# A change to a kernel

A Trainium2 kernel in raw Bass. Each change is traced through the code before it is run; then its result is given, and at the end why.

## The inputs

From the reference program:

~~~python
D_MODEL = 1024
BATCH = 1
SEQ = 256
DEPTH = 1
N_MIXERS = 4
RMS_EPS = 1e-6
N_MOD = 6
SB_HEADS = 16
SB_HEAD_DIM = D_MODEL // SB_HEADS
SB_QBLOCK = 128
GLA_HEADS = 4
GLA_DK = D_MODEL // (2 * GLA_HEADS)
GLA_DV = D_MODEL // GLA_HEADS
GLA_GATE_RANK = 16
GLA_GATE_TAU = 16.0
GLA_CHUNK = 64
GLA_IN = 2 * GLA_HEADS * GLA_DK + 2 * GLA_HEADS * GLA_DV + GLA_GATE_RANK
CONV_WIDTH = 3
DIL_PATTERNS = ((128, 1), (512, 4), (2048, 16))
DIL_GROUPS = len(DIL_PATTERNS)
DIL_HEADS = 8
DIL_HEAD_DIM = 64
DIL_QBLOCK = 128
MOE_GROUPS = 4
MOE_PER_GROUP = 8
MOE_EXPERTS = MOE_GROUPS * MOE_PER_GROUP
MOE_TOPK = 2
MOE_D_FF = D_MODEL // 2
MOE_BLOCK = 128
N_SB = (DEPTH + 3) // N_MIXERS
N_GLA = (DEPTH + 2) // N_MIXERS
N_CONV = (DEPTH + 1) // N_MIXERS
N_DIL = DEPTH // N_MIXERS
CHUNK = 64
M_HEADS = 4
M_HEAD_DIM = D_MODEL // M_HEADS
M_WIDTH = M_HEADS * M_HEAD_DIM
CONV_K = 4
SGU_BLOCK = 128
SGU_GROUPS = 4
SGU_WIDTH = D_MODEL
SGU_GROUP_DIM = SGU_WIDTH // SGU_GROUPS
def setup_inputs(seed=0):
    out = dict(first_inputs(seed))
    for name, value in second_inputs(seed + 1).items():
        if name != "x":
            out[name + "_2"] = value
    return out
def setup_inputs(seed=0):
    import zlib
    import numpy as np
    out = dict(_drawn_inputs(seed))
    spreads = {}
    factors = {'ada_b': 3.695,
     'norm_g': 4.145,
     'moe_b_grp': 8.0,
     'moe_b_exp': 8.0,
     'mlstm_conv_b_2': 8.0,
     'mlstm_b_igate_2': 200.0,
     'mlstm_head_norm_g_2': 4.508,
     'sgu_norm_g_2': 4.004,
     'sgu_norm_b_2': 30.099,
     'ffn2_norm_g_2': 3.111}
    for name, (base, spread) in spreads.items():
        noise = np.random.default_rng([zlib.crc32(name.encode()), seed]).standard_normal(out[name].shape)
        drawn = base * np.exp(spread * noise) if base else spread * noise
        out[name] = __import__('jax').numpy.asarray(drawn.astype(out[name].dtype))
    for name, factor in factors.items():
        out[name] = (out[name] * factor).astype(out[name].dtype)
    return out
~~~

## The kernel

This version passes the check below. Parts that the changes do not touch are left out, as marked.

~~~python
from contextlib import ExitStack
import concourse.bass as bass
from concourse import mybir
FP32 = mybir.dt.float32
INT32 = mybir.dt.int32
F32R = mybir.dt.float32r
ALU = mybir.AluOpType
ACT = mybir.ActivationFunctionType
AX = mybir.AxisListType.X
P = 128
D = 1024
T = 256
NT = T // P
KD = D // P
NB = 512
# ... lines 16 to 27 left out
MH, MD = 4, 256
CONV_K = 4
SG, SGC = 4, 256
# ... lines 31 to 34 left out
HALF = SLOT // 2
PAIRS = HEADS // 2
class BankPlan:
    def __init__(self):
        self.uses, self.emptied, self.filled, self.turn = {}, [0] * 8, [0] * 8, 0
    def use(self, name, bank=None, fills=1):
        if bank is None:
            bank = self.turn % 8
            self.turn += 1
        self.uses[name] = (bank, self.emptied[bank], self.filled[bank])
        self.emptied[bank] += 1
        self.filled[bank] += fills
def plan_banks():
    plan = BankPlan()
    def transposes(j):
        for tt in range(NT):
            for half in range(2):
                plan.use(("T", j, tt, half))
    for j in range(5):
        if j < 4:
            plan.use(("ada", j))
        if j:
            plan.use(("mod", j - 1))
    transposes(0)
    for u in range(4):
        for i in range(2):
            plan.use(("qk", u, i))
    for u in range(2):
        for tt in range(NT):
            plan.use(("v", u, tt))
    for p in range(PAIRS + 2):
        if p < PAIRS:
            for h in (2 * p, 2 * p + 1):
                plan.use(("z", h), bank=h % 4, fills=2)
        if p >= 2:
            plan.use(("o", p - 2), bank=4 + p % 2, fills=0)
        if p < 6:
            plan.use(("ada", 4 + p), bank=6)
        if 1 <= p <= 6:
            plan.use(("mod", 4 + p - 1), bank=7)
    plan.turn = 0
    for u in range(2):
        for tt in range(NT):
            plan.use(("out", u, tt))
    transposes(1)
    plan.use(("router", 0))
    for kind in ("ada", "mod"):
        for j in (10, 11):
            plan.use((kind, j))
    plan.use(("router", 1))
    def ffn(n):
        plan.turn = 0
        for j in range(FF // 256):
            plan.use(("gate", n, j), bank=2 * (j % 2))
            plan.use(("up", n, j), bank=2 * (j % 2) + 1)
        for i in range(4):
            plan.use(("down", n, i), bank=4 + i)
    transposes(2)
    plan.use(("cols",))
    ffn(0)
    plan.turn = 0
    transposes(3)
    plan.use(("if",))
# ... lines 98 to 103 stand in the diff
            plan.use(("uT",))
        if u == 3:
            plan.use(("Mbc", 0))
            plan.use(("Mbc", 1))
            plan.use(("Mt",))
            plan.use(("ws",))
    for u in range(2):
        for tt in range(NT):
            plan.use(("mv", u, tt))
    for u in range(4):
        for tt in range(NT):
            plan.use(("mz", u, tt))
        plan.use(("s", u))
    for u in range(2):
        for h in (2 * u, 2 * u + 1):
            for tt in range(NT):
                plan.use(("num", h, tt))
        for tt in range(NT):
            plan.use(("mo", u, tt))
    for u in range(2):
        for tt in range(NT):
            plan.use(("mgm", u, tt))
    for tt in range(NT):
        for half in range(2):
            plan.use(("sv", tt, half))
    for u in range(2):
        for tt in range(NT):
            plan.use(("mgs", u, tt))
    transposes(4)
    for u in range(2):
        for tt in range(NT):
            plan.use(("mout", u, tt))
    transposes(5)
    ffn(1)
    return plan.uses
class Chain:
    def __init__(self, engine, sem):
        self.engine, self.sem, self.count = engine, sem, 0
    def step(self, ins):
        self.count += 1
        ins.then_inc(self.sem, 1)
        return self.count
    def link(self, ins):
        self.engine.wait_ge(self.sem, self.step(ins))
    def wait(self, count):
        self.engine.wait_ge(self.sem, count)
def build_program(nc, x_in, c_in, ada_w, ada_b, norm_g, final_g, sb_w_in, sb_w_out, moe_w_grp, moe_b_grp,
                  moe_w_exp, moe_b_exp, moe_w_gate, moe_w_up, moe_w_down, ffn1_norm_g, ffn1_w_in, ffn1_w_out,
                  mix_norm_g, w_mix_in, conv_w, conv_b, b_igate, b_fgate, head_g, sgu_g, sgu_b, sgu_w_s,
# ... lines 153 to 155 left out
    with ctx:
# ... lines 157 to 173 left out
        def area(name, offset, *sizes, dt=FP32):
            return shaped(place(name, offset, [P, *sizes], dt)[0][:], sizes)
        def sem(name):
            return ctx.enter_context(nc.semaphore(name))
        BASE = -(-nc.sbuf_base // 64) * 64
        TAIL, TAIL_END, REST, REST_END = RING_B * SLOT, RING_A * SLOT, 32792, 53192
# ... lines 180 to 185 left out
        ident = sb("ident", [P, P])
# ... lines 187 to 191 left out
        pick = sb("pick", [MH, MH, P])
# ... lines 193 to 200 left out
        gbias = sb("gbias", [P, 2 * MH])
        wif = sb("wif", [P, KD, 2 * MH])
# ... lines 203 to 238 left out
        hTh = area("hTh", TAIL + 4 * HALF, KD, T, dt=F32R)
        hTl = area("hTl", TAIL + 5 * HALF, KD, T, dt=F32R)
        assert TAIL + 6 * HALF <= TAIL_END
        actTh = area("actTh", REST, NF, T, dt=F32R)
        actTl = area("actTl", REST + 5632, NF, T, dt=F32R)
        sil = area("sil", REST + 11264, 2, NB)
        prod = area("prod", REST + 12288, 2, NB)
        mqkT = area("mqkT", REST, 2 * KD, T)
        sig_o = area("sig_o", REST, NT, D)
        sig_gm = area("sig_gm", REST + 2048, NT, D)
        conv = area("conv", REST + 4096, 2, NB)
        sdec = area("sdec", REST + 4096, 2, BLK)
        vx = area("vx", REST + 5120, NT, MH, MD + 1)
        zu = area("zu", REST + 7176, NT, D)
        wrows = area("wrows", REST + 7176, SG, P)
        zv = area("zv", REST + 9224, NT, D)
        decay = area("decay", REST + 11272, MH, BLK)
# ... lines 256 to 266 stand in the diff
        head_var = small[:, 424:432]
        cols = small[:, 0:84]
        def slot_a(n):
            s = n % RING_A
            return ring[:, s * SLOT:(s + 1) * SLOT]
        def slot_b(n):
            s = n % RING_B
            return ring[:, s * SLOT:(s + 1) * SLOT]
        bank_full = [sem(f"bank{b}_full") for b in range(8)]
        bank_free = [sem(f"bank{b}_free") for b in range(8)]
        wa_in = [sem(f"wa{s}_in") for s in range(RING_A)]
        wb_in = [sem(f"wb{s}_in") for s in range(RING_B)]
        consts = sem("consts")
        x_in_s, c_in_s, ada_b_s, rt_s, colrow_s, ws_s, if_s, gsg_s, out_s = (sem(n) for n in (
            "x_landed", "c_landed", "ada_b_landed", "router_landed", "colrows_landed", "ws_landed", "if_landed",
            "gain_sg_landed", "out_stored"))
        gain_in = [sem(f"gain_landed{i}") for i in range(8)]
        part_s = sem("ada_part")
        ada_b2_s = sem("ada_b_rest_landed")
        early_hT, oh_s = sem("early_hT_high"), sem("att_o_high")
# ... lines 287 to 293 stand in the diff
        rs_ready = sem("rs_ready")
        var_ready, inv_ready = sem("var_ready"), sem("inv_ready")
        hn_ready = sem("hn_ready")
        dve_s, act_s, pool_s = sem("dve_steps"), sem("act_steps"), sem("pool_steps")
        z_log, z_sp, z_spm, z_a, z_am, z_o = (sem(n) for n in (
            "att_log", "att_sp", "att_sp_masked", "att_a", "att_a_masked", "att_o"))
        r_diff, r_exp, r_sel, r_done = sem("rt_diff"), sem("rt_exp"), sem("rt_selected"), sem("rt_done")
        qk_s, zf_s, fl_s = sem("qk_silu"), sem("f_abs"), sem("f_log")
        lf_s, u_s, m_s, em_s = sem("logf"), sem("u_ready"), sem("m_ready"), sem("em_ready")
        d_s, dm_s = sem("decay_exp"), sem("decay_masked")
        vn_s, hg_s, gg_s, ws_m = sem("v_normed"), sem("gates_gained"), sem("gates_times"), sem("ws_masked")
        class Experts:
            def __init__(self, tag, credit):
                self.credit = credit
                self.used = sem(f"{tag}_used")
                self.sel, self.xa, self.xv, self.sg, self.h = (sem(f"{tag}_{n}") for n in (
                    "sel", "x_copied_act", "x_copied_dve", "silu", "hidden"))
                self.hT, self.y, self.acc = (sem(f"{tag}_{n}") for n in (
                    "hiddenT", "y_gated", "accumulated"))
                self.x_full, self.hT_full, self.c_full = (sem(f"{tag}_{n}") for n in (
                    "x_full", "hT_full", "combined_full"))
                self.steps = sem(f"{tag}_steps")
        main, over = Experts("moe", 0), Experts("over", RING_A)
        over_in = [sem(f"over{s}_in") for s in range(RING_A)]
# ... lines 318 to 327 left out
        def open_bank(pe, name):
            b, n, _ = uses[name]
            if n:
                pe.wait_ge(bank_free[b], n)
            return psum[:, b, :]
        def filled(ins, name):
            ins.then_inc(bank_full[uses[name][0]], 1)
        def await_full(eng, name, nth=1):
            b, _, f = uses[name]
            eng.wait_ge(bank_full[b], f + nth)
            return psum[:, b, :]
        def emptied(ins, name):
            ins.then_inc(bank_free[uses[name][0]], 1)
        def await_copied(eng, name):
            b, n, _ = uses[name]
            eng.wait_ge(bank_free[b], n + 1)
# ... lines 344 to 348 left out
        mix_cols = {"q": 0, "k": D, "v": 2 * D, "o": 3 * D, "z": 4 * D + 2 * MH,
                    "gm": 6 * D + 2 * MH, "gs": 7 * D + 2 * MH}
# ... lines 351 to 358 left out
        for n, unit in enumerate(units_b):
            first_half.append(len(halves))
            for i in range(1 if unit[0] == "down" and unit[2] == n_out - 1 else 2):
# ... lines 362 to 366 left out
                elif unit[0] == "mix" and unit[1] in ("q", "k"):
                    bank_name = ("cq", mix_units.index(unit[1:]), i)
# ... lines 369 to 435 left out
        def _(sp):
# ... lines 437 to 468 left out
            with sp.If(longest > CAP):
# ... lines 470 to 475 left out
                sp.wait_ge(x_ready, 4)
# ... lines 477 to 503 left out
        def _(pool):
            chain = Chain(pool, pool_s)
            g = nc.gpsimd
            for t, v in ((ident, 0.0), (neg_ge, -1.0), (lt, 1.0), (le, 1.0), (pick, 0.0), (strip, 0.0)):
# ... lines 508 to 513 left out
            g.affine_select(out=ident, in_=ident, compare_op=ALU.not_equal, fill=1.0, base=0,
# ... lines 515 to 521 left out
            g.affine_select(out=pick, in_=pick, compare_op=ALU.not_equal, fill=1.0, base=0,
                            pattern=[[-1, MH], [0, P]], channel_multiplier=1).then_inc(consts, 1)
# ... lines 524 to 530 left out
            pool.wait_ge(early_h, 1)
            g.tensor_tensor(out=early_half(0, ewl), in0=early_raw(0), in1=early_half(0, ewh).bitcast(FP32),
                            op=ALU.subtract).then_inc(early_l, 1)
            def diag(t):
                return t.rearrange("p (b q) -> p b q", b=3)[:, 0::2, :]
            def keep_causal(m, done):
                g.affine_select(out=m, in_=m, compare_op=ALU.is_gt, fill=0.0, base=0,
                                pattern=[[0, 2], [1, P]], channel_multiplier=-1).then_inc(done, 1)
            for p in range(PAIRS + 1):
                for i in range(2):
                    h = 2 * p + i
                    if p < PAIRS:
                        pool.wait_ge(z_sp, h + 1)
                        keep_causal(diag(att_sp[:, h % 4, :]), z_spm)
# ... lines 545 to 550 stand in the diff
                g.affine_select(out=m, in_=m, compare_op=ALU.is_ge, fill=0.0, base=0,
                                pattern=[[0, 2], [1, P]], channel_multiplier=-1).then_inc(dm_s, 1)
            pool.wait_ge(gain_in[5], 16)
            for tt in range(NT):
                for u in range(2):
                    await_copied(pool, ("mo", u, tt))
                g.tensor_tensor(out=sig_o[:, tt, :], in0=sig_o[:, tt, :], in1=gain1, op=ALU.mult).then_inc(gg_s, 1)
            for u in range(2):
                sl = slice(NB * u, NB * u + NB)
                for tt in range(NT):
                    pool.wait_ge(gg_s, tt + 1)
                    await_copied(pool, ("mgm", u, tt))
                    g.tensor_tensor(out=sig_gm[:, tt, sl], in0=sig_gm[:, tt, sl], in1=sig_o[:, tt, sl], op=ALU.mult)\
                     .then_inc(hg_s, 1)
        @block.scalar
        def _(act):
            a = nc.scalar
            chain = Chain(act, act_s)
            def row(v):
                return v.partition_broadcast(P)
# ... lines 571 to 574 left out
            act.dma_start(gain0, row(norm_g[0, 0])).then_inc(gain_in[0], 16)
            act.wait_ge(c_in_s, 16)
            a.activation(ccol[:, 1, :], ccol[:, 0, :], ACT.Silu).then_inc(c_silu, 1)
            def squares(i, tiles=range(NT)):
# ... lines 579 to 582 left out
                for tt in tiles:
                    if 1 <= i <= 3:
                        act.wait_ge(x_ready, NT * (i - 1) + tt + 1)
                    elif i:
                        await_copied(act, {4: ("down", 0, 2 * tt + 1), 5: ("mout", 1, tt), 6: ("down", 1, 2 * tt + 1)}[i])
# ... lines 588 to 596 left out
            def transposed(j):
                for half in range(2):
                    b = await_full(act, ("T", j, 0, half))
                    emptied(a.activation(hT[:, 4 * half:4 * half + 4, 0:P], by_k(b, 4), ACT.Copy),
# ... lines 601 to 603 left out
            with nc.allow_non_contiguous_dma(reason="36 router columns"):
                act.dma_start(wr[:, :, 0:GROUPS], moe_w_grp[0].rearrange("(p k) n -> p k n", k=KD)).then_inc(rt_s, 16)
                act.dma_start(wr[:, :, GROUPS:], moe_w_exp[0].rearrange("(p k) n -> p k n", k=KD)).then_inc(rt_s, 16)
                act.dma_start(wif, mixin_v[:, :, 4 * D:4 * D + 2 * MH]).then_inc(if_s, 16)
            act.dma_start(rbias[:, 0:GROUPS], row(moe_b_grp[0])).then_inc(rt_s, 16)
            act.dma_start(rbias[:, GROUPS:], row(moe_b_exp[0])).then_inc(rt_s, 16)
            act.dma_start(gbias[:, 0:MH], row(b_igate[0])).then_inc(if_s, 16)
            act.dma_start(gbias[:, MH:], row(b_fgate[0])).then_inc(if_s, 16)
# ... lines 612 to 632 left out
            act.dma_start(gain0, row(final_g)).then_inc(gain_in[2], 16)
            act.dma_start(gain1, row(norm_g[0, 1])).then_inc(gain_in[1], 16)
            for u in range(4):
                early_high(2 * u + 2)
                b = await_full(act, ("qk", u, 0))
                emptied(a.activation(qkT[:, 4 * u:4 * u + 2, :], by_k(b, 2), ACT.Copy,
# ... lines 639 to 645 left out
            for p in range(PAIRS + 2):
# ... lines 647 to 657 left out
                for g in (2 * p - 2, 2 * p - 1):
                    if 1 <= p <= PAIRS:
                        await_copied(act, ("z", g))
# ... lines 661 to 672 left out
            act.dma_start(gain1, row(ffn1_norm_g[0])).then_inc(gain_in[3], 16)
# ... lines 674 to 685 left out
            for j in (10, 11):
                b = await_full(act, ("ada", j))
                emptied(a.activation(adp[:, j % 2, :], b, ACT.Copy), ("ada", j))
                await_copied(act, ("ada", j))
                act.sem_inc(part_s, 1)
            for j in (10, 11):
                b = await_full(act, ("mod", j))
                emptied(a.activation(modb[:, 5, NB * (j % 2):NB * (j % 2) + NB], b, ACT.Copy), ("mod", j))
# ... lines 694 to 726 left out
            def high_of_hT():
                for tt in range(NT):
                    for half in range(2):
                        b = await_full(act, ("T", turn[0], tt, half))
                        a.activation(hTh[:, 4 * half:4 * half + 4, P * tt:P * tt + P], by_k(b, 4), ACT.Copy)\
# ... lines 732 to 734 left out
            def ffn(n):
                def silu(j):
# ... lines 737 to 739 left out
                    emptied(a.activation(sil[:, j % 2, :], b, ACT.Silu), ("gate", n, j))
# ... lines 741 to 744 left out
                base = at_b["in", n, 0]
                a.preload_act_table_set("silu_and_others")
                step(base)
                for j in range(n_in):
                    step(base + j + 1, lambda: silu(j), lambda: high(j - 1) if j else None)
                high(n_in - 1)
                for j in range(1, n_out):
                    step(base + n_in + j)
            squares(2)
            squares(3)
            split_to(2)
            act.dma_start(gain0, row(mix_norm_g[0])).then_inc(gain_in[4], 16)
            high_of_hT()
# ... lines 758 to 771 stand in the diff
                a.preload_act_table_set("natural_log_exp_and_others")
                act.wait_ge(zf_s, 1)
# ... lines 774 to 779 stand in the diff
                if n >= 2:
                    act.wait_ge(qk_s, n - 1)
                for f in range(2):
                    ft = 2 * n + f
                    last = a.activation(conv[:, n % 2, T * f:T * f + T], b[:, T * f:T * f + T], ACT.Identity,
                                        scale=cols[:, 48 + ft:49 + ft], bias=cols[:, 64 + ft:65 + ft])
                last.then_inc(tap_s, 1)
            def qk_silu(n):
                await_copied(act, ("cq", n // 2, n % 2))
                a.activation(mqkT[:, 2 * n:2 * n + 2, :], by_k(conv[:, n % 2, :], 2), ACT.Silu).then_inc(qk_s, 1)
            step(mix0, forget)
            for u in range(4):
                split_to(first_half[mix0 + u + 2] + 1)
                tap(2 * u)
# ... lines 794 to 797 left out
            def decays():
                for i in range(2):
                    await_copied(act, ("Mbc", i))
                    for h in (2 * i, 2 * i + 1):
                        a.activation(decay[:, h, :], decay[:, h, :], ACT.Exp, scale=-1.0).then_inc(d_s, 1)
                await_copied(act, ("Mt",))
                a.activation(small[:, 160:168], small[:, 160:168], ACT.Exp, scale=-1.0).then_inc(em_s, 1)
            def copies(name, u, dst, func, tiles=(0, 1)):
                for tt in tiles:
                    b = await_full(act, (name, u, tt))
                    emptied(a.activation(dst(tt), b, func), (name, u, tt))
            def part(t, u):
                return lambda tt: t[:, tt, NB * u:NB * u + NB]
            def spatial_weights():
                b = await_full(act, ("ws",))
                emptied(a.activation(wsT, by_k(b, 4), ACT.Copy), ("ws",))
            def v_copy(u):
                b = await_full(act, ("mv", u, 0))
                emptied(a.activation(vx[:, 0, 2 * u:2 * u + 2, 0:MD], by_k(b, 2), ACT.Copy), ("mv", u, 0))
            def heads(u):
                for h in (2 * u, 2 * u + 1):
                    for tt in range(NT):
                        b = await_full(act, ("num", h, tt))
                        a.activation(hm[:, tt, MD * h:MD * h + MD], b[:, 0:MD], ACT.Copy)
                        emptied(a.activation(small[:, 432 + 2 * h + tt:433 + 2 * h + tt], b[:, MD:MD + 1], ACT.Copy),
# ... lines 823 to 842 left out
            act.dma_start(gain1, row(final2_g)).then_inc(gain_in[7], 16)
# ... lines 844 to 854 left out
        def _(dve):
# ... lines 856 to 858 left out
            def strided(row):
                return row.rearrange("p (k q) -> p q k", k=KD)
            def plain(row):
                return row.rearrange("p (q k) -> p q k", k=KD)
            def norm(i, gain, shift=None, dst=hn, ready=None, tiles=range(NT), place_at=plain):
                for tt in tiles:
# ... lines 865 to 867 left out
                    ins = v.scalar_tensor_tensor(at_row, plain(x[:, tt, :]), rs[:, i, tt:tt + 1], plain(gain),
                                                 ALU.mult, ALU.mult)
                    if shift is not None:
                        link(ins)
                        ins = v.tensor_tensor(at_row, at_row, plain(shift), ALU.add)
                    ins.then_inc(hn_ready if ready is None else ready, 1)
            def transposed(j):
                for half in range(2):
                    b = await_full(dve, ("T", j, 1, half))
                    emptied(v.tensor_copy(hT[:, 4 * half:4 * half + 4, P:T], by_k(b, 4)), ("T", j, 1, half))
            dve.wait_ge(c_silu, 1)
            v.tensor_copy(crep, ccol[:, 1, :].unsqueeze(2).to_broadcast([P, KD, CAP])).then_inc(c_rep, 1)
            def ada_part(j):
# ... lines 881 to 883 left out
                emptied(v.tensor_copy(adp[:, j % 2, :], b), ("ada", j))
                await_copied(dve, ("ada", j))
                r = adp[0:1, j % 2, :]
                v.tensor_tensor(r, r, modb[0:1, j // 2, NB * (j % 2):NB * (j % 2) + NB], ALU.add).then_inc(part_s, 1)
            def ada_sum(j):
                b = await_full(dve, ("mod", j))
                emptied(v.tensor_copy(modb[:, j // 2, NB * (j % 2):NB * (j % 2) + NB], b), ("mod", j))
# ... lines 891 to 896 left out
            await_copied(dve, ("mod", 3))
# ... lines 898 to 901 left out
            for tt in range(NT):
                for half in range(2):
                    b = bank(("T", 0, tt, half))
                    dve.wait_ge(early_hT, 2 * tt + half + 1)
                    sl = (slice(None), slice(4 * half, 4 * half + 4), slice(P * tt, P * tt + P))
                    emptied(v.tensor_tensor(ehTl[sl], by_k(b, 4), ehTh[sl].bitcast(FP32), ALU.subtract),
# ... lines 908 to 914 left out
            for u in range(4):
                early_rest(2 * u + 2)
                b = await_full(dve, ("qk", u, 1))
                emptied(v.tensor_scalar(qkT[:, 4 * u + 2:4 * u + 4, :], by_k(b, 2),
                                        DH ** -0.5 if u < 2 else 1.0, None, ALU.mult), ("qk", u, 1))
                early_rest(2 * u + 3)
            for u in range(2):
                if u == 0:
                    early_rest(10)
                for tt in range(NT):
                    b = await_full(dve, ("v", u, tt))
                    emptied(v.tensor_copy(vtok[:, tt, NB * u:NB * u + NB], b), ("v", u, tt))
# ... lines 927 to 936 left out
            def weight_logs(g):
# ... lines 938 to 940 left out
                emptied(v.tensor_scalar(att_a[:, g % 4, :], b[:, 0:BLK], 0.0, None, ALU.min), ("z", g))
            for p in range(PAIRS + 2):
# ... lines 943 to 953 left out
                if p >= 2:
# ... lines 955 to 957 left out
                    emptied(v.tensor_tensor(oTl[:, n, :], b[:, 0:T], oTh[:, n, :].bitcast(FP32), ALU.subtract), ("o", n))
            early_rest(13)
            await_copied(dve, ("mod", 9))
# ... lines 961 to 963 left out
            for u in range(2):
                for tt in range(NT):
                    b = await_full(dve, ("out", u, tt))
                    step = adp[:, tt, :]
                    ins = v.tensor_tensor(step, b, modb[:, 2, NB * u:NB * u + NB], ALU.mult)
                    emptied(ins, ("out", u, tt))
                    await_copied(dve, ("out", u, tt))
                    part = x[:, tt, NB * u:NB * u + NB]
                    ins = v.tensor_tensor(part, part, step, ALU.add)
                    if u == 1:
                        ins.then_inc(x_ready, 1)
# ... lines 975 to 1002 left out
            ins = v.tensor_tensor(logit, b[:, 0:P].rearrange("p (a n) -> p a n", a=NT)[:, :, 0:36],
                                  rbias.unsqueeze(1).to_broadcast([P, NT, 36]), ALU.add)
            emptied(ins, ("router", 0))
            await_copied(dve, ("router", 0))
# ... lines 1007 to 1043 left out
            ins = v.scalar_tensor_tensor(posm, b[:, 0:64].rearrange("p (a n) -> p a n", a=NT), 1.0, chosen,
                                         ALU.add, ALU.mult)
            emptied(ins, ("router", 1))
            await_copied(dve, ("router", 1))
            link(v.tensor_scalar(posm, posm, -1.0, None, ALU.add))
            def expert_steps(g, it, S, steps):
# ... lines 1050 to 1065 left out
                for half in range(2):
                    sl = slice(NB * half, NB * half + NB)
# ... lines 1068 to 1075 left out
            await_copied(dve, ("mod", 11))
# ... lines 1077 to 1089 left out
            dve.sem_inc(x_ready, NT)
# ... lines 1091 to 1105 left out
            def rest_of_hT():
                for tt in range(NT):
                    for half in range(2):
# ... lines 1109 to 1111 left out
                        sl = (slice(None), slice(4 * half, 4 * half + 4), slice(P * tt, P * tt + P))
                        emptied(v.tensor_tensor(hTl[sl], by_k(b, 4), hTh[sl].bitcast(FP32), ALU.subtract), name)
                turn[0] += 1
            def ffn(n):
                def product(j):
                    await_copied(dve, ("gate", n, j))
                    b = await_full(dve, ("up", n, j))
                    if j >= 2:
                        dve.wait_ge(rest_s, n * n_in + j - 1)
                    emptied(v.tensor_tensor(prod[:, j % 2, :], sil[:, j % 2, :], b, ALU.mult), ("up", n, j))
                    await_copied(dve, ("up", n, j))
                    dve.sem_inc(prod_s, 1)
# ... lines 1124 to 1129 left out
                for j in range(n_in):
                    step(base + j + 1, lambda: product(j), lambda: rest(j - 1) if j else None)
# ... lines 1132 to 1134 left out
            def down(n, tt):
                for half in range(2):
# ... lines 1137 to 1139 left out
                    emptied(v.scalar_tensor_tensor(part, b, 0.5, part, ALU.mult, ALU.add), name)
            norm(2, gain0, dst=x, ready=x_ready)
# ... lines 1142 to 1145 left out
            dve.wait_ge(wif_s, 1)
            v.tensor_tensor(wifl, wif, wifh.bitcast(FP32), ALU.subtract).then_inc(wif_s, 1)
            ffn(0)
            dve.wait_ge(gain_in[4], 16)
            for tt in range(NT):
                down(0, tt)
                norm(4, gain0, tiles=[tt])
            rest_of_hT()
            fabs = small[:, 96:104]
            gates = small[:, 104:120].rearrange("p (a n) -> p a n", a=NT)
            fabs3 = fabs.rearrange("p (a n) -> p a n", a=NT)
            lf = small[:, 120:128].rearrange("p (a n) -> p a n", a=NT)
            u8 = small[:, 128:136].rearrange("p (a n) -> p a n", a=NT)
            b8 = small[:, 136:144].rearrange("p (a n) -> p a n", a=NT)
            m8 = small[:, 160:168].rearrange("p (a n) -> p a n", a=NT)
            uT = small[0:MH, 168:168 + T]
            mix0 = at_b["mix", "q", 0]
# ... lines 1163 to 1172 stand in the diff
                v.scalar_tensor_tensor(lf, gates[:, :, MH:], 0.0, fabs3, ALU.min, ALU.subtract).then_inc(lf_s, 1)
            def conv_pair(u):
                for k in range(1, CONV_K):
                    for i in range(2):
                        n = 2 * u + i
                        if k == 1:
                            b = await_full(dve, ("cq", u, i))
                            dve.wait_ge(tap_s, n + 1)
                        b = bank(("cq", u, i))
                        for f in range(2):
                            ft = 2 * n + f
                            w = cols[:, (CONV_K - 1 - k) * 16 + ft:(CONV_K - 1 - k) * 16 + ft + 1]
                            o = conv[:, i, T * f + k:T * f + T]
                            ins = v.scalar_tensor_tensor(o, b[:, T * f:T * f + T - k], w, o, ALU.mult, ALU.add)
                        if k == CONV_K - 1:
                            emptied(ins, ("cq", u, i))
                        else:
                            last = chain.step(ins)
# ... lines 1191 to 1194 left out
            def running():
                b = await_full(dve, ("B",))
                emptied(v.tensor_copy(b8, b[:, 0:8].rearrange("p (a n) -> p a n", a=NT)), ("B",))
                await_copied(dve, ("B",))
                v.tensor_tensor(u8, gates[:, :, 0:MH], b8, ALU.subtract).then_inc(u_s, 1)
            def maxima():
                b = await_full(dve, ("uT",))
                emptied(v.tensor_copy(uT, b[0:MH, 0:T]), ("uT",))
                await_copied(dve, ("uT",))
                v.tensor_tensor_scan(mT, uT, uT, 0.0, ALU.max, ALU.max).then_inc(m_s, 1)
            def exponents():
                for i in range(2):
# ... lines 1207 to 1212 left out
                    emptied(last, ("Mbc", i))
                b = await_full(dve, ("Mt",))
                emptied(v.tensor_tensor(m8, b8, b[:, 0:8].rearrange("p (a n) -> p a n", a=NT), ALU.add), ("Mt",))
            def v_copy(u):
# ... lines 1217 to 1219 left out
                emptied(v.tensor_copy(vx[:, 1, 2 * u:2 * u + 2, 0:MD], by_k(b, 2)), ("mv", u, 1))
            def score(h):
# ... lines 1222 to 1226 left out
                emptied(v.scalar_tensor_tensor(sdec[:, h % 2, :], b[:, 0:BLK], MD ** -0.5, decay[:, h, :],
                                               ALU.mult, ALU.mult), ("s", h))
            vst = small[:, 440:452].rearrange("p (a n) -> p a n", a=2)
            vst2 = small[:, 452:464].rearrange("p (a n) -> p a n", a=2)
            vmv = spatial_stat
            def spatial_stats():
                for tt in range(NT):
                    for u in range(2):
                        await_copied(dve, ("mz", u, tt))
# ... lines 1236 to 1240 left out
            def spatial_norm(tt):
                if tt == 0:
                    dve.wait_ge(inv_ready, 1)
                    link(v.reciprocal(spatial_var, spatial_var))
                    dve.wait_ge(gsg_s, 32)
                z = zv[:, tt, :]
                link(v.tensor_scalar(z, z, vmv[:, tt, 0:1], vmv[:, tt, 1:2], ALU.subtract, ALU.mult))
                link(v.tensor_tensor(z, z, gain_sg, ALU.mult))
                v.tensor_tensor(z, z, gain_sb, ALU.add).then_inc(vn_s, 1)
            stat = small[:, 464:512].rearrange("p (a n) -> p a n", a=8)
            mv = small[:, 512:528].rearrange("p (a n) -> p a n", a=8)
            dens, nd, nv = small[:, 432:440], small[:, 528:536], head_var
            nd3 = nd.rearrange("p (h t) -> p h t", h=MH)
            def head(n):
                return hm[:, n % 2, MD * (n // 2):MD * (n // 2) + MD]
            def head_stats():
                for n in range(8):
                    await_copied(dve, ("num", n // 2, n % 2))
# ... lines 1259 to 1280 left out
            def spatial_out():
                for tt in range(NT):
                    for half in range(2):
                        b = await_full(dve, ("sv", tt, half))
                        for i in range(2):
                            s = 2 * half + i
                            part = zu[:, tt, SGC * s:SGC * s + SGC]
                            ins = v.scalar_tensor_tensor(part, b[:, SGC * i:SGC * i + SGC], cols[:, 80 + s:81 + s],
                                                         part, ALU.add, ALU.mult)
                        emptied(ins, ("sv", tt, half))
            def merge(u):
                sl = slice(NB * u, NB * u + NB)
                for tt in range(NT):
                    await_copied(dve, ("sv", tt, u))
                    await_copied(dve, ("mgs", u, tt))
                    link(v.tensor_tensor(zu[:, tt, sl], zu[:, tt, sl], zv[:, tt, sl], ALU.mult))
                    ins = v.tensor_tensor(hn[:, tt, sl], hn[:, tt, sl], zu[:, tt, sl], ALU.add)
                    if u == 1:
                        ins.then_inc(hn_ready, 1)
# ... lines 1300 to 1310 left out
            def spatial_mask():
                await_copied(dve, ("ws",))
# ... lines 1313 to 1325 left out
            def mixed(u, tt):
                b = await_full(dve, ("mout", u, tt))
                part = x[:, tt, NB * u:NB * u + NB]
                emptied(v.tensor_tensor(part, part, b, ALU.add), ("mout", u, tt))
# ... lines 1330 to 1342 left out
        def _(pe):
            t = nc.tensor
            def transposes(j, tiles=range(NT)):
                for tt in tiles:
                    pe.wait_ge(hn_ready, NT * j + tt + 1)
                    for half in range(2):
                        b = open_bank(pe, ("T", j, tt, half))
                        for i in range(4):
                            c = 4 * half + i
                            last = t.transpose(b[:, P * i:P * i + P], hn[:, tt, P * c:P * c + P], ident)
                        filled(last, ("T", j, tt, half))
            def await_hT(j):
                for tt in range(NT):
                    for half in range(2):
                        await_copied(pe, ("T", j, tt, half))
# ... lines 1358 to 1370 left out
            def next_half():
# ... lines 1372 to 1378 left out
            def product(dst, stationary, moving, first, final):
                (sh, sl), (mh, ml) = stationary, moving
                t.matmul(dst, sh, mh, start=first, stop=False, skip_group_check=True)
                t.matmul(dst, sh, ml, start=False, stop=False, skip_group_check=True)
                return t.matmul(dst, sl, mh, start=False, stop=final, skip_group_check=True)
            def split_feature_unit(names, take, src):
                for name in names:
                    _, uh, ul, _ = take()
                    b = open_bank(pe, name)
                    for f in range(2):
                        for k in range(KD):
                            c = slice(P * f, P * f + P)
                            last = product(b[:, T * f:T * f + T], (uh[:, k, c], ul[:, k, c]),
                                           (src[0][:, k, :], src[1][:, k, :]), k == 0, k == KD - 1)
                    filled(last, name)
            def split_token_unit(names, take, src):
                banks = [open_bank(pe, name) for name in names]
                for i in range(2):
                    h, uh, ul, done = take()
                    uh, ul = by_k(uh, 4), by_k(ul, 4)
                    for tt in range(NT):
                        for k in range(4):
                            c, tok = 4 * i + k, slice(P * tt, P * tt + P)
                            last = product(banks[tt], (src[0][:, c, tok], src[1][:, c, tok]),
                                           (uh[:, k, :], ul[:, k, :]), c == 0, c == KD - 1)
                        if i == 1:
                            filled(last, names[tt])
                    done(h, last)
            def ada(j):
                w = landed_a(("ada", j))
                b = open_bank(pe, ("ada", j))
# ... lines 1410 to 1413 left out
                filled(last, ("ada", j))
            def ada_sum(j):
                b = open_bank(pe, ("mod", j))
# ... lines 1417 to 1421 left out
                filled(last, ("mod", j))
# ... lines 1423 to 1431 left out
            for u in range(4):
                split_feature_unit([("qk", u, 0), ("qk", u, 1)], next_early, (ehTh, ehTl))
            for u in range(2):
                split_token_unit([("v", u, 0), ("v", u, 1)], next_early, (ehTh, ehTl))
            for u in range(4):
                for i in range(2):
                    await_copied(pe, ("qk", u, i))
            for u in range(2):
                for tt in range(NT):
                    await_copied(pe, ("v", u, tt))
            for p in range(PAIRS + 2):
                if p < PAIRS:
                    heads = []
                    for i in range(2):
                        po = DH * i
                        heads.append((qkT[po:po + DH, p, :], qkT[po:po + DH, KD + p, :],
                                      open_bank(pe, ("z", 2 * p + i))))
                    for q, k, b in heads:
                        t.matmul(b[:, 0:T], k[:, 0:P], q, start=True, stop=True)
                    for i, (q, k, b) in enumerate(heads):
                        last = t.matmul(b[:, T:BLK], k[:, P:T], q[:, P:T], start=False, stop=True,
                                        skip_group_check=True)
                        filled(last, ("z", 2 * p + i))
                if 1 <= p <= PAIRS:
                    for g in (2 * p - 2, 2 * p - 1):
# ... lines 1457 to 1461 left out
                        filled(last, ("z", g))
                if p >= 2:
                    n = p - 2
                    b = open_bank(pe, ("o", n))
# ... lines 1466 to 1479 left out
            for p in range(KD):
                await_copied(pe, ("o", p))
# ... lines 1482 to 1486 left out
            b = open_bank(pe, ("router", 0))
            for tt in range(NT):
                if tt:
                    transposes(1, [tt])
                for half in range(2):
                    await_copied(pe, ("T", 1, tt, half))
# ... lines 1493 to 1495 left out
            filled(last, ("router", 0))
# ... lines 1497 to 1501 left out
            b = open_bank(pe, ("router", 1))
# ... lines 1503 to 1508 left out
            filled(last, ("router", 1))
            for name in [("T", 1, tt, i) for tt in range(NT) for i in range(2)] + [("router", 0), ("router", 1)]:
                await_copied(pe, name)
            def expert_group(it, S, first, landed):
# ... lines 1513 to 1518 left out
                for tt in range(NT):
                    last = t.transpose(psum[:, 3, P * tt:P * tt + P],
                                       m_wsel[:, tt].rearrange("p e s -> p (e s)"), ident)
# ... lines 1522 to 1540 left out
                for f in range(KF_E):
                    last = t.transpose(psum[:, 2, P * f:P * f + P], m_h[:, P * f:P * f + P], ident)
# ... lines 1543 to 1577 left out
            b = open_bank(pe, ("cols",))
            filled(t.transpose(b[:, 0:84], rows84, ident[0:84, 0:84]), ("cols",))
            def ffn(n):
                for j in range(n_in):
                    banks = [open_bank(pe, (kind, n, j)) for kind in ("gate", "up")]
                    for f in range(2):
                        h, uh, ul, _ = next_half()
                        for i, kind in enumerate(("gate", "up")):
                            for k in range(KD):
                                last = product(banks[i][:, T * f:T * f + T], (uh[:, k, i, :], ul[:, k, i, :]),
                                               (hTh[:, k, :], hTl[:, k, :]), k == 0, k == KD - 1)
                            if f == 1:
                                filled(last, (kind, n, j))
                        half_done(h, last)
                banks = [open_bank(pe, ("down", n, i)) for i in range(4)]
                def down(c, tt, weights):
                    uh, ul = by_k(weights[0], 2), by_k(weights[1], 2)
                    for half in range(2):
                        tok, col = slice(P * tt, P * tt + P), slice(NB * half, NB * half + NB)
                        last = product(banks[2 * tt + half], (actTh[:, c, tok], actTl[:, c, tok]),
                                       (uh[:, c % 2, col], ul[:, c % 2, col]), c == 0, c == NF - 1)
                        if c == NF - 1:
                            filled(last, ("down", n, 2 * tt + half))
                    return last
                for pair in range(NF // 2):
                    h, *weights, _ = next_half()
                    pe.wait_ge(rest_s, n * n_in + pair + 1)
                    for tt in range(NT):
                        for c in (2 * pair, 2 * pair + 1):
                            last = down(c, tt, weights)
                    half_done(h, last)
            await_hT(2)
            ffn(0)
            transposes(3)
# ... lines 1612 to 1627 stand in the diff
                    t.matmul(b[:, 0:4], le, lf[:, 0, :], start=True, stop=True)
                    t.matmul(b[:, 4:8], ones, lf[:, 0, :], start=True, stop=False)
                    filled(t.matmul(b[:, 4:8], le, lf[:, 1, :], start=False, stop=True), ("B",))
                if u == 2:
                    b = open_bank(pe, ("uT",))
                    pe.wait_ge(u_s, 1)
                    t.transpose(b[0:MH, 0:P], u8[:, 0, :], ident)
                    filled(t.transpose(b[0:MH, P:T], u8[:, 1, :], ident), ("uT",))
                if u == 3:
                    pe.wait_ge(m_s, 1)
                    for i in range(2):
                        b = open_bank(pe, ("Mbc", i))
                        for h in range(2):
                            last = t.matmul(b[:, T * h:T * h + T], pick[:, 2 * i + h, :], mT, start=True, stop=True)
                        filled(last, ("Mbc", i))
                    b = open_bank(pe, ("Mt",))
                    t.transpose(b[:, 0:MH], mT[:, 0:P], ident[0:MH, 0:MH])
                    filled(t.transpose(b[:, MH:2 * MH], mT[:, P:T], ident[0:MH, 0:MH]), ("Mt",))
                    b = open_bank(pe, ("ws",))
                    pe.wait_ge(ws_s, 16)
                    for s in range(SG):
                        last = t.transpose(b[:, P * s:P * s + P], wrows[:, s, :], ident)
                    filled(last, ("ws",))
            for u in range(2):
                split_token_unit([("mv", u, tt) for tt in range(NT)], next_half, (hTh, hTl))
            for u in range(4):
                split_token_unit([("mz", u, tt) for tt in range(NT)], next_half, (hTh, hTl))
# ... lines 1655 to 1657 left out
                b = open_bank(pe, ("s", h))
# ... lines 1659 to 1663 left out
                filled(last, ("s", h))
            for u in range(2):
                for tt in range(NT):
                    await_copied(pe, ("mv", u, tt))
            for u in range(2):
                for h in (2 * u, 2 * u + 1):
                    await_copied(pe, ("s", h))
                    s = sdec[:, h % 2, :]
                    b = open_bank(pe, ("num", h, 0))
                    filled(t.matmul(b[:, 0:MD + 1], s[:, 0:P], vx[:, 0, h, :], start=True, stop=True), ("num", h, 0))
                    b = open_bank(pe, ("num", h, 1))
                    t.matmul(b[:, 0:MD + 1], s[:, P:T], vx[:, 0, h, :], start=True, stop=False)
                    filled(t.matmul(b[:, 0:MD + 1], s[:, T:BLK], vx[:, 1, h, :], start=False, stop=True), ("num", h, 1))
                split_token_unit([("mo", u, tt) for tt in range(NT)], next_half, (hTh, hTl))
            for u in range(2):
                split_token_unit([("mgm", u, tt) for tt in range(NT)], next_half, (hTh, hTl))
            pe.wait_ge(ws_m, 1)
            for tt in range(NT):
                pe.wait_ge(vn_s, tt + 1)
                for half in range(2):
                    b = open_bank(pe, ("sv", tt, half))
# ... lines 1685 to 1688 left out
                    filled(last, ("sv", tt, half))
            for u in range(2):
                split_token_unit([("mgs", u, tt) for tt in range(NT)], next_half, (hTh, hTl))
            transposes(4)
            await_hT(4)
            for u in range(2):
                split_token_unit([("mout", u, tt) for tt in range(NT)], next_half, (hTh, hTl))
# ... lines 1696 to 1717 left out
~~~

## The check

Each version is built for the chip and then run in the instruction-level simulator with its race detector on. The run must end, and the outputs must be finite and agree with the reference within bounds. A version can fail by a data race, a semaphore race, a deadlock, NaN or inf, wrong values, a read of memory that it has not written, or a refusal by the build. The simulator fills memory that was never written with NaN and refuses most reads of bytes that still belong to an earlier tile. The race detector takes semaphore waits and drains, with what follows from them, as order. Queue order serves between TensorE's matmuls and transposes, except in the row-tile case below; on another engine it does not order a compute instruction's write after an earlier compute instruction's read, whatever the distance. It also counts as data races, when nothing orders them, two engines on one PSUM bank and 32-partition quadrant, reads included; two matmuls from different row tiles of one tiling mode into one bank and quadrant; and two Pool instructions in which different Q7 cores both read or both write the same 16 partitions, the cores being counted from each operand's start partition. A wait on an engine's compute instruction covers its earlier compute instructions. Most reads of SBUF or PSUM bytes last written under another tensor's name are refused, padding included.

## Change 1, to the kernel above

~~~diff
--- before.py
+++ after.py
@@ -98,6 +98,8 @@
     for u in range(4):
         for i in range(2):
             plan.use(("cq", u, i))
+            if u == 0 and i == 0:
+                plan.use(("gates",))
         if u == 0:
             plan.use(("B",))
         if u == 2:
@@ -256,11 +258,12 @@
         wsT = area("wsT", REST + 12808, SG, P)
         gain_sg = area("gain_sg", REST + 13320, D)
         gain_sb = area("gain_sb", REST + 14344, D)
-        wifh = area("wifh", REST + 15368, KD, 2 * MH, dt=F32R)
-        wifl = area("wifl", REST + 15432, KD, 2 * MH, dt=F32R)
+        wifp = area("wifp", REST + 13320, KD, 2, P, dt=F32R)
+        wifh, wifl = wifp[:, :, 0, 0:2 * MH], wifp[:, :, 1, 0:2 * MH]
         small = area("small", REST + 15496, 800)
         mT = small[0:MH, 536:536 + T]
         assert REST + 15496 + 800 <= HOLE
+        gT = small[0:2 * MH, 168:168 + T]
         hm = hn
         spatial_stat = small[:, 144:148].rearrange("p (a n) -> p a n", a=NT)
         spatial_var = spatial_stat[:, :, 1]
@@ -287,7 +290,7 @@
         early_h, early_l, early_mid = sem("early_high"), sem("early_rest"), sem("early_half_used")
         hTh_s, split_h, split_l, mid_used = sem("hT_high"), sem("split_high"), sem("split_rest"), sem("half_used")
         act_h, prod_s, rest_s = sem("act_high"), sem("act_product"), sem("act_rest")
-        tap_s, wif_s = sem("conv_tap"), sem("wif_split")
+        tap_s, wif_s, wif_zero = sem("conv_tap"), sem("wif_split"), sem("wif_cleared")
         c_silu, c_rep = sem("c_silu"), sem("c_rep")
         x_ready = sem("x_ready")
         ss_ready = sem("ss_ready")
@@ -545,6 +548,8 @@
                     if p >= 1:
                         pool.wait_ge(z_a, h - 2 + 1)
                         keep_causal(diag(att_a[:, (h - 2) % 4, :]), z_am)
+            pool.wait_ge(x_ready, 2 * NT)
+            g.memset(wifp.bitcast(FP32), 0.0).then_inc(wif_zero, 1)
             for h in range(MH):
                 pool.wait_ge(d_s, h + 1)
                 m = diag(decay[:, h, :])
@@ -758,14 +763,13 @@
             b = await_full(act, ("cols",))
             emptied(a.activation(cols, b[:, 0:84], ACT.Copy), ("cols",))
             act.wait_ge(if_s, 48)
+            act.wait_ge(wif_zero, 1)
             a.activation(wifh, wif, ACT.Copy).then_inc(wif_s, 1)
             act.dma_start(gain1, row(head_g[0])).then_inc(gain_in[5], 16)
             ffn(0)
             squares(4)
             high_of_hT()
             act.dma_start(wrows, sgu_w_s[0].rearrange("g t s -> t g s")).then_inc(ws_s, 16)
-            act.dma_start(gain_sg, row(sgu_g[0])).then_inc(gsg_s, 16)
-            act.dma_start(gain_sb, row(sgu_b[0])).then_inc(gsg_s, 16)
             act.dma_start(gain0, row(ffn2_norm_g[0])).then_inc(gain_in[6], 16)
             mix0 = at_b["mix", "q", 0]
             def forget():
@@ -774,6 +778,9 @@
                 fabs = small[:, 96:104]
                 chain.link(a.activation(fabs, fabs, ACT.Exp, scale=-1.0))
                 a.activation(fabs, fabs, ACT.Ln, bias=1.0).then_inc(fl_s, 1)
+                await_full(act, ("if",))
+                act.dma_start(gain_sg, row(sgu_g[0])).then_inc(gsg_s, 16)
+                act.dma_start(gain_sb, row(sgu_b[0])).then_inc(gsg_s, 16)
                 a.preload_act_table_set("silu_and_others")
             def tap(n):
                 b = await_full(act, ("cq", n // 2, n % 2))
@@ -1163,10 +1170,12 @@
             def gates_in():
                 dve.wait_ge(if_s, 48)
                 b = await_full(dve, ("if",))
+                emptied(v.tensor_copy(gT, b[0:2 * MH, 0:T]), ("if",))
+                b = await_full(dve, ("gates",))
                 ins = v.tensor_tensor(gates, b[:, 0:16].rearrange("p (a n) -> p a n", a=NT),
                                       gbias.unsqueeze(1).to_broadcast([P, NT, 2 * MH]), ALU.add)
-                emptied(ins, ("if",))
-                await_copied(dve, ("if",))
+                emptied(ins, ("gates",))
+                await_copied(dve, ("gates",))
                 v.scalar_tensor_tensor(fabs3, gates[:, :, MH:], -1.0, gates[:, :, MH:], ALU.mult, ALU.max)\
                  .then_inc(zf_s, 1)
                 dve.wait_ge(fl_s, 1)
@@ -1612,16 +1621,20 @@
             await_hT(3)
             pe.wait_ge(wif_s, 2)
             b = open_bank(pe, ("if",))
-            for tt in range(NT):
-                tok = slice(P * tt, P * tt + P)
-                for k in range(KD):
-                    last = product(b[:, 8 * tt:8 * tt + 8], (hTh[:, k, tok], hTl[:, k, tok]),
-                                   (wifh[:, k, :], wifl[:, k, :]), k == 0, k == KD - 1)
+            for k in range(KD):
+                last = product(b[:, 0:T], (wifp[:, k, 0, :], wifp[:, k, 1, :]), (hTh[:, k, :], hTl[:, k, :]),
+                               k == 0, k == KD - 1)
             filled(last, ("if",))
             lf = small[:, 120:128].rearrange("p (a n) -> p a n", a=NT)
             u8 = small[:, 128:136].rearrange("p (a n) -> p a n", a=NT)
             for u in range(4):
-                split_feature_unit([("cq", u, 0), ("cq", u, 1)], next_half, (hTh, hTl))
+                split_feature_unit([("cq", u, 0)], next_half, (hTh, hTl))
+                if u == 0:
+                    b = open_bank(pe, ("gates",))
+                    await_copied(pe, ("if",))
+                    t.transpose(b[:, 0:2 * MH], gT[:, 0:P], ident[0:2 * MH, 0:2 * MH])
+                    filled(t.transpose(b[:, 2 * MH:4 * MH], gT[:, P:T], ident[0:2 * MH, 0:2 * MH]), ("gates",))
+                split_feature_unit([("cq", u, 1)], next_half, (hTh, hTl))
                 if u == 0:
                     b = open_bank(pe, ("B",))
                     pe.wait_ge(lf_s, 1)
~~~

### Trace

1. The hunks in order.
 - Plan: one use `("gates",)` between `("cq",0,0)` and `("cq",0,1)`.
 - Areas: `wifp` at REST+13320, with `wifh` and `wifl` as slices of it; `gT = small[0:8, 168:424]`.
 - Semaphore `wif_zero`.
 - Pool: wait `x_ready` 4, then memset `wifp`.
 - ScalarE: wait `wif_zero` before writing `wifh`; the `gain_sg` and `gain_sb` DMAs move into `forget`.
 - VectorE `gates_in`: copies bank "if" to `gT`, then reads bank "gates".
 - TensorE: "if" becomes weights stationary with 256 token columns; two transposes fill "gates"; the `cq` pairs are split into single calls.

2. Banks. `plan.turn = 0` precedes `transposes(3)`, which takes banks 0 to 3. Then if=4, cq00=5, gates=6, cq01=7, B=0, cq10=1, cq11=2, cq20=3, cq21=4, uT=5, cq30=6, cq31=7, Mbc=0 and 1, Mt=2, ws=3, mv=4 to 7. TensorE opens if, cq00, gates, cq01, B: the same order. Does a new bank partner form a cycle? cq21 now waits for "if", which the `gT` copy empties. uT waits for cq00, which `conv_pair(0)` empties. That needs cq00, cq01 and taps 0 and 1, all fed before uT. cq30 waits for gates, emptied in `gates_in`. From mv on, reuse is still eight uses back. `ffn` resets the turn. The part of the VectorE call order that is left out would have to put `maxima` ahead of `conv_pair(0)` to break this; nothing printed suggests that.

3. Space. `wifp` is 8*2*128 = 2048 words, REST+13320 to 15368. `gain_sg` is 13320 to 14344 and `gain_sb` 14344 to 15368, so it overlays exactly these two. `wsT` ends at 12808+512 = 13320. During `ffn(0)`, `actTl` ends at 11264 and `prod` at 12288+1024 = 13312. Nothing printed for the FFN touches `wifp`.

4. Is the memset early for older users of those bytes? Pool waits `x_ready` 2*NT = 4. The two `("out",1,tt)` additions bring 2, and `dve.sem_inc(x_ready, NT)` after the expert section brings 4. That same value lets ScalarE start `squares(2)` (waits 3 and 4). The earlier layout of these bytes is in omitted lines, so an older reader beyond the expert section cannot be excluded by name; none is printed. The Pool instructions right before the memset are the attention masks, whose inputs precede `x_ready` 2. Progress: value 4 does not depend on `wif_zero`, and ScalarE needs `wif_zero` only after `squares(2)`, `squares(3)` and `high_of_hT`. Pool's next wait, `d_s`, is far later.

5. Order of the `wifp` writers. Memset increments `wif_zero`; ScalarE waits 1, writes `wifp[:, :, 0, 0:8]`, increments `wif_s` to 1; VectorE waits 1, reads `wifh`, writes `wifp[:, :, 1, 0:8]`, increments to 2; TensorE waits 2. The chain carries the memset to TensorE. Columns 8 to 127 of each half hold zero, so the stationary operand has no unwritten bytes. All writes go under the name `wifp`.

6. Are the operands legal? The memset takes an FP32 view of a float32r area in SBUF on Pool, which may write SBUF. Zero has the same bits in both dtypes. Whether the build asks that float32r matmul operands come from a float32r write is something the Trainium skill does not say; the zeros are already exact. Stationary is [128,128], moving [128,256], output `b[:, 0:256]`, 1 KiB, within one bank.

7. The arithmetic. Old: output row = token, columns 8*tt+n. New: for each k, out[n, t] sums wif[p,k,n]*hT[p,k,t], with high*high, high*low and low*high terms as before. `start` is true only at k=0 on the first of the three matmuls, `stop` at k=7. The PSUM page of the Trainium skill says a first flagged matmul clears the bank's bits in the quadrants written; here all four quadrants are written by one group, so nothing else is disturbed.

8. The transpose back. `gT[:, 0:128]` is [8,128] with identity [8,8], output [128,8] at columns 0 to 8; the second half goes to 8 to 16. VectorE reads `b[:, 0:16]` as (2, 8): tt by gate, matching `gbias` and the `MH:` slice. TensorE waits `await_copied(pe, ("if",))`, met by the `gT` copy's own increment, so the data has landed. The VectorE copy starts after bank "if" is full. No engine touches "gates" during the transposes, since VectorE awaits its full count.

9. `gT` shares columns 168 to 424 with `uT`. VectorE writes `uT` after `await_full(dve, ("uT",))`. TensorE fills uT after the gates transposes read `gT`, and matmuls complete in program order, so that write-after-read closes. `gates` 104:120, `lf`, `m8` 160:168 and `head_var` from 424 lie outside.

10. The moved DMAs. Could they overwrite `wifp` while TensorE reads it? `await_full(act, ("if",))` is met by the last of the "if" matmuls, after every `wifp` read; `zf_s` implies it as well. Earlier writers are behind `wif_s` 2. `spatial_norm` still waits `gsg_s` 32, both DMAs. No VectorE read comes before that.

11. Can `forget` block the weights cq00 needs? ScalarE's `forget` waits `zf_s`, which now needs cq00 to finish first, hence the first half of unit mix0 split by both engines. `step` is left out. The indices help: `split_to(2)` before `step(base)`, and after `step(mix0, forget)` the loop starts at `first_half[mix0 + u + 2]`. A continuous sequence results if `step(n)` splits unit n+1; then both halves of mix0 are ready before `forget`. If `step(n)` instead split unit n with the function between the halves, half 0 would still be ready, and gates sits after half 0 only. cq01 may wait on later splitting, but gates precedes it.

12. The remaining danger is the same on VectorE: `gates_in` must not follow a split that needs cq01 consumed. With the function between two halves, the first new split needs at most cq00 consumed, and cq00 precedes gates. The wait graph then has no cycle, though the helper's body is unseen.

13. `split_feature_unit` called with one name takes one half each; two calls take the same two halves as before, and cq00, cq01 keep their banks and order.

14. Forecast: no certain fault is found. The riskiest new accesses are the memset over reused bytes, held by `pool.wait_ge(x_ready, 2 * NT)`, and the gate round trip inside the split pipeline, held by gates standing between the two halves. The overlay with `gain_sg` closes by `await_full(act, ("if",))`. A hang through the unseen `step`, or a refusal of the FP32 memset, are the residual possibilities; a pass is expected.

Verdict before the run: it passes the check (chance of passing: 77 in 100).

### Result

The version passed the check. It also gave the right result on a Trainium2 chip.

## Why change 1 passed

A near version deadlocked:

~~~text
DeadlockException: Deadlock detected!
simulate(): machine quiescent with 50 timeline(s) still parked — deadlock:
  core 0 I-1153: parked on SemWait { wait: SyncWait { sync_type: semaphore, id: 159, ant_name: Some("wif_cleared"), wait_mode: sem_ge_imm, wait_value: Some(1), wait_reg: None }, receive_overhead_ns: 8 }
  core 0 I-2261: parked on SemWait { wait: SyncWait { sync_type: semaphore, id: 158, ant_name: Some("wif_split"), wait_mode: sem_ge_imm, wait_value: Some(1), wait_reg: None }, receive_overhead_ns: 7 }
[cut]
~~~

From that version to this one:

~~~diff
--- before.py
+++ after.py
@@ -549,4 +549,6 @@
                         pool.wait_ge(z_a, h - 2 + 1)
                         keep_causal(diag(att_a[:, (h - 2) % 4, :]), z_am)
+            pool.wait_ge(x_ready, 2 * NT)
+            g.memset(wifp.bitcast(FP32), 0.0).then_inc(wif_zero, 1)
             for h in range(MH):
                 pool.wait_ge(d_s, h + 1)
~~~

The easiest place to break is the new `wifp`, where one Pool instruction is both the only writer of the padding and the only increment of `wif_zero`. The chain is `pool.wait_ge(x_ready, 2 * NT)`, then `g.memset(wifp.bitcast(FP32), 0.0).then_inc(wif_zero, 1)`, then `act.wait_ge(wif_zero, 1)` before `wifh`, VectorE's wait on `wif_s` before `wifl`, and `pe.wait_ge(wif_s, 2)`. It also puts the zeros ahead of the 8 real columns in each 128-column half.

The near version lacks exactly the wait and the memset. Its message shows I-1153 parked on `wif_cleared` at 1, likely ScalarE's wait, and I-2261 on `wif_split` at 1, likely VectorE's wait before `wifl`. Nothing else increments `wif_zero`, so ScalarE never reaches the `wifh` copy. The deciding rule comes from the code and the message: a wait needs an increment that will be issued.

The wait is met without circularity: the two attention-output additions give 2, `dve.sem_inc(x_ready, NT)` gives 4, and ScalarE needs `wif_zero` only later. A version with the memset but without the `x_ready` wait is not shown.

The later overlay holds too: `await_full(act, ("if",))` stands before the `gain_sg` and `gain_sb` loads, so TensorE has finished reading `wifp`.

The trace in hindsight. The forecast was right. Steps 4 and 5 decided it: they found what lets the memset run and followed `wif_zero` through to TensorE, the link the near version cuts. Recounting the banks (if=4, gates=6, uT=5), the 2048 words of `wifp` and `x_ready` 2 then 4 agrees with the code. One clause of step 13 is false: `cq00` keeps bank 5, but `cq01` moves from bank 6 to bank 7, as step 2's own list shows; the order is kept and the slip does not touch the verdict. Steps 11 and 12 rested on the left-out body of `step`, and step 4 left older users of the bytes open because those lines are omitted. The run settles the hang doubt, the feared refusal of the FP32 view in the memset, and, for this check, any reported clash with an older user.

To carry over. When a change pads an operand and adds a semaphore for the clearing, find the one instruction that increments it, and check that its own wait can be met before any engine that needs the clearing.
